# A change to a kernel

A Trainium2 kernel in raw Bass. Each change is traced through the code before it is run; then its result is given, and at the end why.

## The inputs

From the reference program:

~~~python
D_MODEL = 1024
BATCH = 1
SEQ = 128
DEPTH = 1
DEC_BATCH = 1
DEC_SEQ = 512
PAST_LEN = 128
GRID_W = 64
BRANCH_WIDTH = 512
N_BRANCH = 3
A_DK = 128
A_DV = 128
A_HEADS = BRANCH_WIDTH // A_DV
A_CHUNK = 16
B_WIDTH = BRANCH_WIDTH
HY_BANDS = 16
HY_EMB = 1 + 2 * HY_BANDS
HY_FFN = 64
C_HEAD_DIM = 64
C_HEADS = BRANCH_WIDTH // C_HEAD_DIM
C_WIDTH = BRANCH_WIDTH
C_DECAY_LORA = 64
C_AAA_LORA = 64
C_GATE_LORA = 128
A_COLS = 3 * A_HEADS * A_DK + A_HEADS * A_DV + BRANCH_WIDTH
B_COLS = 3 * B_WIDTH
C_COLS = 3 * C_WIDTH + 2 * C_DECAY_LORA + 2 * C_AAA_LORA + C_GATE_LORA
IN_COLS = A_COLS + B_COLS + C_COLS + N_BRANCH * D_MODEL
P_HEADS = 8
P_NKEYS = 128
P_EXPERTS = P_NKEYS * P_NKEYS
P_TOPK = 16
P_KEY_DIM = 128
P_BLOCK = 128
EPS = 1e-6
RWKV_GN_EPS = 64e-5
kernel_name = 'hybrid_flow_prefix_trunk_step'
~~~

The reference program's inputs, by name, type and shape:

~~~text
x_prompt: float32 [1, 128, 1024]
x_sample: float32 [1, 512, 1024]
state_hgrn: float32 [1, 1, 2, 4, 128, 128]
state_rwkv: float32 [1, 1, 2, 8, 64, 64]
c: float32 [1, 1024]
c_ctx: float32 [1024]
w_ada: float32 [1, 1024, 6144]
b_ada: float32 [1, 6144]
norm1: float32 [1, 1024]
norm2: float32 [1, 1024]
w_in: float32 [1, 1024, 9088]
hgrn_lb_logits: float32 [2, 1, 512]
hgrn_norm: float32 [1, 128]
hy_conv_w: float32 [1, 3, 1536]
hy_conv_b: float32 [1, 1536]
hy_w1: float32 [1, 33, 64]
hy_b1: float32 [1, 64]
hy_freq1: float32 [1, 64]
hy_w2: float32 [1, 64, 64]
hy_b2: float32 [1, 64]
hy_freq2: float32 [1, 64]
hy_w3: float32 [1, 64, 1024]
hy_delta: float32 [1, 512]
hy_bias: float32 [1, 512]
rw_mu: float32 [1, 1920]
rw_w0: float32 [1, 2, 512]
rw_w2: float32 [1, 2, 64, 512]
rw_a0: float32 [1, 2, 512]
rw_a2: float32 [1, 2, 64, 512]
rw_g2: float32 [1, 128, 512]
rw_kk: float32 [1, 512]
rw_ka: float32 [1, 512]
rw_rk: float32 [1, 8, 64]
rw_ln_g: float32 [1, 512]
rw_ln_b: float32 [1, 512]
w_branch: float32 [1, 3, 512, 1024]
w_out: float32 [1, 1024, 1024]
p_wq: float32 [1, 1024, 1024]
p_key1: float32 [1, 128, 64]
p_key2: float32 [1, 128, 64]
p_u: float32 [1, 16384, 1024]
p_v: float32 [1, 16384, 1024]
final_norm: float32 [1024]
~~~

## The kernel

This version passes the check below. Parts that the changes do not touch are left out, as marked.

~~~python
import math
from contextlib import ExitStack
import numpy as np
import concourse.bass as bass
from concourse import mybir
F32 = mybir.dt.float32
I32 = mybir.dt.int32
U32 = mybir.dt.uint32
ALU = mybir.AluOpType
ACT = mybir.ActivationFunctionType
AX = mybir.AxisListType.X
P = 128
D = 1024
KD = D // P
LP, LS = 128, 512
T = LP + LS
NCH = T // P
HALF = T // 2
# ... lines 19 to 30 left out
HEADS_P, NKEYS, TOPK = 8, 128, 16
# ... lines 32 to 57 left out
    return K.nc.scalar.activation(out, x, ACT.Ln, scale=scale, bias=K.eps[:, col:col + 1])
def rsqrt_exp(K, out):
    return K.nc.scalar.activation(out, out, ACT.Exp, scale=-0.5)
class Order:
    def __init__(self, sem):
        self.sem, self.n = sem, 0
# ... lines 64 to 68 left out
    def sem(self, name):
        self.taken.append(self.nc.alloc_semaphore(name))
        return self.taken[-1]
# ... lines 72 to 79 left out
    def __init__(self, nc, ctx, K, A, name, chunks, bufs, ps=None):
        self.nc, self.K, self.A, self.chunks, self.bufs = nc, K, A, chunks, bufs
# ... lines 82 to 88 left out
        self.w_in = [K.sem(f"{name}_w_in{i}") for i in range(bufs)]
# ... lines 90 to 109 left out
    def take(self, act, i):
        act.wait_ge(self.used, i + 1)
        self.nc.scalar.activation(self.rows[:, i], self.ps_r[:], ACT.Copy).then_inc(self.row_taken, 1)
    def turn(self, pe, half):
        pe.wait_ge(self.row_taken, 2 * half + 2)
        if half:
            pe.wait_ge(self.mod_done, half)
        for i in range(2 * half, 2 * half + 2):
            last = self.nc.tensor.transpose(self.ps_t[:, i * P:(i + 1) * P], self.rows[:, i], self.K.ident)
        last.then_inc(self.turned, 1)
    def add(self, dve, half):
        K, n = self.K, self.PER * 2
# ... lines 122 to 128 left out
        K = self.K
# ... lines 130 to 136 left out
        self.nc, self.K, self.A, self.chunks = nc, K, A, chunks
# ... lines 138 to 141 left out
        self.w_in, self.used, self.row_taken, self.turned, self.mod_done, self.cleared = (K.sem(name + x) for x in (
            "_w_in", "_used", "_row_taken", "_turned", "_mod_done", "_cleared"))
# ... lines 144 to 166 left out
    def take(self, act, i):
        act.wait_ge(self.used, 2 * i + 2)
        if i:
            act.wait_ge(self.mod_done, i)
        self.nc.scalar.activation(self.rows[:], self.ps_r, ACT.Copy).then_inc(self.row_taken, 1)
    def turn(self, pe, i):
        pe.wait_ge(self.row_taken, i + 1)
        self.nc.tensor.transpose(self.ps_t, self.rows[:], self.K.ident).then_inc(self.turned, 1)
    def add(self, dve, i):
        K, m = self.K, 4 * self.chunks[i]
# ... lines 177 to 182 left out
        K = self.K
# ... lines 184 to 191 left out
    def __init__(self, nc, ctx, K, A, name, tiles, array="w_in", ring=None, ps=None):
        self.array = array
        self.nc, self.K, self.A, self.tiles = nc, K, A, tiles
# ... lines 195 to 200 left out
        self.w_in = [K.sem(f"{name}_w_in{i}") for i in range(self.RING)]
# ... lines 202 to 223 left out
def halves(ap):
    return ap.rearrange("p (c n) -> p c n", c=2)
# ... lines 226 to 228 left out
def hgrn_stage(nc, K, A):
    with ExitStack() as ctx:
        def sb(name, shape):
            return ctx.enter_context(nc.sbuf_tensor("hg_" + name, shape, F32))
        def sem(name):
            return K.sem("hg_" + name)
# ... lines 235 to 368 left out
        S = sb("S", [P, 3, DK])
# ... lines 370 to 537 left out
                    def gates():
                        link(nc.vector.tensor_scalar(fT[:, g], fT[:, g], K.lb[:, 1, g:g + 1], K.lb[:, 0, g:g + 1],
                                                     ALU.mult, ALU.add))
                        if g >= 2:
                            dve.wait_ge(s_done, NCH * (g - 1))
                        link(nc.vector.tensor_scalar(kT[:, b], fT[:, g].rearrange("p (c t) -> p c t", t=P), -1.0,
                                                     1.0, ALU.mult, ALU.add))
                        nc.vector.tensor_scalar(fT[:, g], fT[:, g], 2.0 ** -63, None, ALU.max).then_inc(f_ready, 1)
# ... lines 546 to 649 left out
def hyena_stage(nc, K, A):
    with ExitStack() as ctx:
        def sb(name, shape):
            return ctx.enter_context(nc.sbuf_tensor("hy_" + name, shape, F32))
        def sem(name):
            return K.sem("hy_" + name)
# ... lines 656 to 662 left out
        scale = sb("scale", [P, 2, KW])
        bias = sb("bias", [P, 2, KW])
        ORDER = list(range(4, 12)) + list(range(4))
        with ExitStack() as c1:
            def tb(name, shape):
                return c1.enter_context(nc.sbuf_tensor("hy_" + name, shape, F32))
# ... lines 669 to 1040 left out
MERGE_ORDER = [(m, b) for m in range(KD) for b in range(3)]
GATES = [G_TILE0 + KD * b + m for m, b in MERGE_ORDER]
class Uses:
# ... lines 1044 to 1047 left out
        self.owner, self.value, self.index = [], [], {}
        self.count = {"v": 0, "s": 0}
    def add(self, key, owner):
        self.index[key] = len(self.owner)
# ... lines 1052 to 1063 left out
    def wait_mm(self, eng, key):
        eng.wait_ge(self.mm_done, self.index[key] + 1)
    def read(self, ins, key):
        ins.then_inc(self.sems[self.owner[self.index[key]]], 1)
def rwkv_stage(nc, K, A, x3, h_tok, keys):
    with ExitStack() as ctx:
        def sb(name, shape):
            return ctx.enter_context(nc.sbuf_tensor("rw_" + name, shape, F32))
        def sem(name):
            return K.sem("rw_" + name)
# ... lines 1074 to 1086 left out
        lo = sb("lo", [P, 3, T])
        w2, a2 = shared(W), shared(W)
# ... lines 1089 to 1095 stand in the diff
        gate_mm, gate_taken, gate_out = sem("gate_mm"), sem("gate_taken"), sem("gate_out")
        emitted = [0]
        def gate_load(sp, i):
            if i >= 2:
                sp.wait_ge(gate_mm, i - 1)
# ... lines 1101 to 1123 stand in the diff
            pr = Projection(nc, c1, K, A, "rw", list(range(A_TILES + B_TILES, G_TILE0)))
            pp = c1.enter_context(nc.sbuf_tensor("rw_pp", [P, 2, LP + 2], F32))
            gp = c1.enter_context(nc.sbuf_tensor("rw_gp", [P, 2, 10, GRID_W + 2], F32))
            side = c1.enter_context(nc.sbuf_tensor("rw_side", [P, 2, LS], F32))
            zeroed, mixed, lo_act, y_out = sem("zeroed"), sem("mixed"), sem("lo_act"), sem("y_out")
            with nc.Block() as block:
                @block.sync
                def _(sp):
                    for i in range(C_TILES):
                        pr.load(sp, i)
                        if i == 3:
                            for b in range(2):
                                sp.dma_start(A["y_scratch"][b], K.yT[b][:]).then_inc(y_out, 16)
                            for t, n in ((w2, "rw_w2"), (a2, "rw_a2")):
# ... lines 1138 to 1149 stand in the diff
                    for i in range(C_TILES):
                        act.wait_ge(pr.proj_done, i + 1)
# ... lines 1152 to 1158 left out
                        nc.scalar.activation(gp[:, b, 1 + r0:9, 1:1 + GRID_W],
                                             o[:, 1].rearrange("p (r c) -> p r c", c=GRID_W),
                                             ACT.Copy).then_inc(pr.proj_taken, 1)
# ... lines 1162 to 1188 left out
        with ExitStack() as c1:
# ... lines 1190 to 1194 left out
            with nc.Block() as block:
# ... lines 1196 to 1200 left out
                def _(pe):
                    for j in range(4):
                        pe.wait_ge(sq_done, j + 1)
                        if j >= 2:
                            pe.wait_ge(ms_done, j - 1)
                        for c in range(2):
# ... lines 1207 to 1213 stand in the diff
                        for j in range(4):
                            last = nc.tensor.transpose(ps_t[:, c % 2, j * P:(j + 1) * P],
# ... lines 1216 to 1218 left out
                def _(act):
# ... lines 1220 to 1222 left out
                    for j in range(4):
                        act.wait_ge(sum_done, j + 1)
                        rsqrt_log(K, halves(sq[:, j]), ps[:, j % 2, :, 0:HALF], 1.0, "unit").then_inc(ms_done, 1)
# ... lines 1226 to 1228 left out
                    for c in range(NCH):
                        act.wait_ge(v_done, c + 1)
                        nc.scalar.activation(v_tok[:, c], ps_t[:, c % 2], ACT.Copy).then_inc(v_taken, 1)
# ... lines 1232 to 1242 left out
        with ExitStack() as c1:
            def wb(name, shape):
                return c1.enter_context(nc.sbuf_tensor("rw_" + name, shape, F32))
# ... lines 1246 to 1258 left out
            D_, D2, U2, D4 = (own[0][:, n] for n in range(4))
# ... lines 1260 to 1299 left out
                return flat(key, NCH * t).rearrange("p (c t) -> p c t", t=t)
# ... lines 1301 to 1314 stand in the diff
                    for t, n in ((mask, "rw_mask"), (bmask, "rw_bmask"), (reset, "reset"), (ident64, "ident64")):
# ... lines 1316 to 1319 left out
                    for w in range(8):
                        for n, i in enumerate(TILES_OF[w]):
# ... lines 1322 to 1324 left out
                            if i + 2 < len(GATES):
                                gate_load(sp, i + 2)
                            gate_store(sp, i)
                    sp.wait_ge(s_ready, 8)
                    sp.dma_start(A["out_rwkv"][7], Sout[:]).then_inc(s_out, 16)
                    sp.wait_ge(s_out, 16 * 8)
                    sp.wait_ge(gate_out, 16 * len(GATES))
                @block.tensor
                def _(pe):
                    pe.wait_ge(ld_in, 32)
                    def product(key, pairs, n=NCH):
# ... lines 1336 to 1340 left out
                    def decays(w):
                        d, j = w // 4, w % 4
                        rows = slice(64 * d, 64 * d + 64)
                        for key, wt, x in (((w, "w"), w2, lo[rows, 0]), ((w, "a"), a2, lo[rows, 1])):
                            use.wait_free(pe, key)
                            o = ring[:, use.slot(key)].rearrange("p (c n) -> p c n", c=2)
                            for c in range(2):
                                last = nc.tensor.matmul(o[:, c, 0:HALF], wt[rows, j * P:(j + 1) * P],
# ... lines 1349 to 1355 stand in the diff
                        pe.wait_ge(ops_ready, w + 1)
                        for key, src in (((w, "bt"), bT), ((w, "kt"), kd)):
                            product(key, lambda o, c: nc.tensor.transpose(o, src[:, c], K.ident))
# ... lines 1359 to 1514 left out
                    def take(key, dst, t=P, rows=slice(0, P)):
                        use.wait_mm(act, key)
                        use.read(nc.scalar.activation(dst[rows], chunks(key, t)[rows], ACT.Copy), key)
# ... lines 1518 to 1702 left out
        with ExitStack() as c1:
            def mb(name, shape):
                return c1.enter_context(nc.sbuf_tensor("mg_" + name, shape, F32))
            RINGW, UNITS = 6, 5
# ... lines 1707 to 1731 left out
            with nc.Block() as block:
                @block.sync
                def _(sp):
                    def weights(n):
                        if n >= RINGW:
                            f = n - RINGW
                            if f < PAIRS:
                                sp.wait_ge(br_mm, f // 2 + 1)
                            elif f < PAIRS + KD:
                                sp.wait_ge(out_mm, f - PAIRS + 1)
                            else:
                                sp.wait_ge(q_mm, f - PAIRS - KD + 1)
                        if n < PAIRS:
                            i = 3 * (2 * (n % 4)) + n // 4
                            ins = sp.dma_start(wpair(n), A["w_branch"][i:i + 4:3].rearrange("a p k n -> p a k n"))
                        elif n < PAIRS + KD:
                            ins = sp.dma_start(w[:, n % RINGW], A["w_out"][n - PAIRS])
                        else:
                            ins = sp.dma_start(w[:, n % RINGW], A["p_wq"][n - PAIRS - KD])
                        ins.then_inc(w_in[n % RINGW], 16)
# ... lines 1752 to 1778 left out
                    def weights(n):
                        pe.wait_ge(w_in[n % RINGW], 16 * (n // RINGW + 1))
# ... lines 1781 to 1834 left out
                    def tokens():
                        pe.wait_ge(shifted, KD)
                        for k in range(KD):
                            last = nc.tensor.transpose(ps[:, TOK + k // 4, (k % 4) * P:(k % 4 + 1) * P], h[:, k], K.ident)
                        last.then_inc(tok_mm, 1)
# ... lines 1840 to 1934 left out
                def _(dve):
# ... lines 1936 to 1961 left out
                    def branch(q):
# ... lines 1963 to 1975 left out
                    def outputs(half):
                        dve.wait_ge(out_mm, 4 * half + 4)
# ... lines 1978 to 2011 left out
                    add_bonus(4)
# ... lines 2013 to 2019 stand in the diff
PER = RING // BATCH
def peer_stage(nc, K, A, x3, h_tok0, keys):
    with ExitStack() as ctx:
        def sb(name, shape, dt=F32):
            return ctx.enter_context(nc.sbuf_tensor("pr_" + name, shape, dt))
        def sem(name):
            return K.sem("pr_" + name)
# ... lines 2027 to 2038 left out
        gate = sb("gate", [P, 3, HEADS_P, TOPK])
# ... lines 2040 to 2044 left out
        RINGW = 4
        w, mg = K.early_w, K.early_gate
# ... lines 2047 to 2060 left out
        w_in = [sem(f"w_in{i}") for i in range(RINGW)]
        g_in = [sem(f"g_in{i}") for i in range(GRING)]
        (s_mm, s_taken, arg_done, exp_done, routed, u_used, dots_done, gelu_done, w_done, diag_done, v_used, y_done,
         y_taken, now_done, slot_free, t_done, added, half_taken, half_t, half_added, half_sq) = (sem(x) for x in (
             "s_mm", "s_taken", "arg_done", "exp_done", "routed", "u_used", "dots_done", "gelu_done", "w_done",
             "diag_done", "v_used", "y_done", "y_taken", "now_done", "slot_free", "t_done", "added", "half_taken",
# ... lines 2067 to 2072 stand in the diff
             "root_done", "scaled", "shifted", "q_mm", "q_taken", "tok_mm", "tok_taken"))
        iota = K.con[:, CCOL["iota"]:CCOL["iota"] + TOPK]
        wpair = lambda n: w[:, n % RINGW].rearrange("p (a k) n -> p a k n", a=2)
        CUTS = [[(0, 1), (1, 3), (3, 5), (5, 8)], [(0, 2), (2, 5), (5, 8)]] + [[(0, HEADS_P)]] * (NCH - 2)
# ... lines 2077 to 2083 left out
        BRANCHES = 3 * KD
        HALVES = 2 * TURNS
        TASKS = {}
        def plan(what, first, at):
            c, h = at[0]
            for x, n in enumerate(at[1]):
                for _ in range(n):
                    TASKS.setdefault((c + (h + x) // HALVES, (h + x) % HALVES), []).append((what, first))
                    first += 1
        plan("branch", EARLY, ((0, 0), [2] * 8))
        plan("out", 0, ((0, 9), [2, 1] * 2 + [2]))
        plan("sums", 0, ((0, 15), [1]))
# ... lines 2096 to 2113 stand in the diff
            n = USERS.index(task)
            if task[0] == "scores":
                last = {}
                for what, i in USERS[max(n - 4, 0):n]:
                    last[what] = max(i, last.get(what, 0))
# ... lines 2119 to 2124 stand in the diff
            return tiles[:, BANK[what, i], 0:GW]
        def tokens(g):
            return slice(LP + GW * g, LP + GW * g + GW)
        def own(g):
            return slice(GW * g, GW * g + GW)
        with nc.Block() as block:
# ... lines 2131 to 2165 stand in the diff
                    sp.dma_start(A["out_y"][:, :, o], x3[:, :, o]).then_inc(fin_out, 16)
                o = slice((NCH - 1) * P, T)
# ... lines 2168 to 2173 left out
            def _(pool):
                moved = [0]
                def turn(c, i, half, order, first):
                    g = i + c * TURNS
                    nc.gpsimd.tensor_copy(now[:, half], experts[:, c % 3, bass.ds(i * RING, RING)]).then_inc(
                        now_done, 1)
                    pool.wait_ge(now_done, order + (moved[0] + 1))
                    for r in range(RING):
                        if not first:
                            pool.wait_ge(v_used, (g - 1) * RING + r + 1)
                            pool.sem_inc(slot_free, 1)
                        nc.gpsimd.indirect_dma_start(
                            out=rows[:, r].rearrange("p u d -> p (u d)"), out_offset=None, in_=A["p_uv"],
                            in_offset=bass.IndirectOffsetOnAxis(ap=now[:, half, r:r + 1], axis=0)).then_inc(
                                rows_in[r], 16)
# ... lines 2189 to 2204 left out
            def _(pe):
                def weights(n):
                    if n >= RINGW:
                        pe.wait_ge(w_in[n % RINGW], 16 * (n // RINGW))
                def free(task):
# ... lines 2210 to 2215 stand in the diff
                            pe.wait_ge(out_taken, i + 1)
                        elif what == "sums":
                            pe.wait_ge(log_done, i + 1)
                        else:
                            pe.wait_ge(q_taken, i + 1)
                def transposes(c, src, done):
                    for k in range(KD):
# ... lines 2223 to 2232 stand in the diff
                            last = nc.tensor.matmul(tile(what, i), wpair(n)[:, j % 2, k], K.yT[b][:, k, tokens(g)],
# ... lines 2234 to 2241 stand in the diff
                        for k in range(KD):
                            last = nc.tensor.matmul(tile(what, i), w[:, n % RINGW, k], hs_[:, k, own(g)],
                                                    start=(k == 0), stop=(k == KD - 1))
                        last.then_inc(out_mm, 1)
                    elif what == "sums":
                        free((what, i))
                        pe.wait_ge(sq_done, KD * (i + 1))
                        for k in range(KD):
                            last = nc.tensor.matmul(tile(what, i), K.ones, sq[:, k, tokens(i)], start=(k == 0),
# ... lines 2251 to 2258 stand in the diff
                        for k in range(KD):
                            last = nc.tensor.matmul(tile(what, i), w[:, n % RINGW, k], hs_[:, k, own(g)],
                                                    start=(k == 0), stop=(k == KD - 1))
                        last.then_inc(q_mm, 1)
# ... lines 2263 to 2269 left out
                def scores(c):
# ... lines 2271 to 2274 left out
                    for h in range(HEADS_P):
                        for a in range(2):
# ... lines 2277 to 2279 left out
                            last.then_inc(s_mm, 1)
# ... lines 2281 to 2283 left out
                def turn(c, i, first, y_of=None, planned=True):
                    g = i + c * TURNS
                    for r in range(RING):
                        if r == RING // 2 and y_of is not None:
                            pe.wait_ge(y_taken, y_of + 1)
                            transposes(y_of, lambda k: y_tok[:, k * P:(k + 1) * P], t_done)
                        if r == RING // 2 and planned:
                            tasks(c, 2 * i)
                        if c == 0 and r in BY_VECTOR:
                            pe.wait_ge(acc_done, 1 + len(BY_VECTOR) * i + BY_VECTOR.index(r) + 1)
                            continue
                        pe.wait_ge(rows_in[r], 16 * (g + 1))
                        pe.wait_ge(diag_done, g * RING + r + 1)
                        for a in range(2):
                            last = nc.tensor.matmul(ps_y[:, c % 2, a], diag[:, r], rows[:, r, 1, a * 512:(a + 1) * 512],
                                                    start=(first and r == 0), stop=False, skip_group_check=True)
                        last.then_inc(v_used, 2 if c == 0 and r - 1 in BY_VECTOR else 1)
                    if planned:
                        tasks(c, 2 * i + 1)
# ... lines 2303 to 2310 left out
                def combine(c):
# ... lines 2312 to 2316 left out
                    if c < 2:
                        for i in range(TURNS):
                            if i:
                                turn(c, i, False)
                            if c and i == 6:
                                final_sums(c - 1)
# ... lines 2323 to 2334 stand in the diff
                    pe.wait_ge(v_used, (c + 1) * SLOTS)
                    if c == 0:
                        for a in range(2):
# ... lines 2338 to 2362 left out
            def _(act):
                def take(c):
                    act.wait_ge(s_mm, 16 * (c + 1))
                    if c:
                        act.wait_ge(routed, parts_to(c - 1))
                    nc.scalar.activation(s[:], ps_s[:].rearrange("p a h n -> p (a h) n"), ACT.Copy).then_inc(s_taken, 1)
                def softmax(part):
                    c, h0, h1 = PARTS[part]
                    act.wait_ge(arg_done, part + 1)
                    nc.scalar.activation(gate[:, c % 3, h0:h1], gate[:, c % 3, h0:h1], ACT.Exp).then_inc(exp_done, 1)
                def weigh(c, i, o):
                    flat_gate = gate[:, c % 3].rearrange("p h k -> p (h k)")
                    for r in range(o.start, o.stop):
                        nc.scalar.activation(weight[:, r:r + 1], flat_gate[:, bass.ds(i * RING + r, 1)], ACT.Copy,
                                             scale=act8[:, r:r + 1]).then_inc(w_done, 1)
                def turn(c, i, first=False, between=None, planned=True):
                    g = i + c * TURNS
                    for b in range(PER):
                        if b == PER // 2 and planned:
                            follow(c, 2 * i)
                        if b == PER // 2 and between is not None:
                            between()
                        o = slice(b * BATCH, (b + 1) * BATCH)
                        act.wait_ge(dots_done, g * PER + (b + 1))
                        nc.scalar.activation(act8[:, o], dot8[:, o], ACT.Gelu_apprx_tanh).then_inc(gelu_done, 1)
                        act.wait_ge(gelu_done, g * PER + (b + 1))
                        weigh(c, i, o)
                        for r in range(o.start, o.stop):
                            act.wait_ge(w_done, g * RING + (r + 1))
                            if not first:
                                act.wait_ge(v_used, (g - 1) * RING + r + 1)
                            nc.scalar.activation(diag[:, r], K.ident, ACT.Copy,
                                                 scale=weight[:, r:r + 1]).then_inc(diag_done, 1)
                    if planned:
                        follow(c, 2 * i + 1)
                def turns(c, first, end):
                    with act.Fori(first, end) as i:
                        turn(c, i, planned=False)
                def last_turn(c):
                    g = TURNS - 1 + c * TURNS
                    for b, o in enumerate(LAST):
# ... lines 2404 to 2407 left out
                        for r in range(o.start, o.stop):
                            act.wait_ge(w_done, g * RING + r + 1)
                            act.wait_ge(v_used, (g - 1) * RING + r + 1)
                            nc.scalar.activation(diag[:, r], K.ident, ACT.Copy,
                                                 scale=weight[:, r:r + 1]).then_inc(diag_done, 1)
                def take_y(c):
# ... lines 2414 to 2416 left out
                    nc.scalar.activation(y_tok[:].rearrange("p (a n) -> p a n", a=2), ps_y[:, c % 2],
                                         ACT.Copy).then_inc(y_taken, 1)
                def take_tok(c):
                    act.wait_ge(tok_mm, c)
                    nc.scalar.activation(h_tok[c % 2].rearrange("p (a n) -> p a n", a=2), ps_y[:, c % 2],
                                         ACT.Copy).then_inc(tok_taken, 1)
                def open_gate(i):
# ... lines 2424 to 2435 stand in the diff
                                sq_done, 1)
                        elif what == "q":
                            g, h = divmod(x, KD)
                            act.wait_ge(q_mm, x + 1)
                            nc.scalar.activation(q_s[:, h, tokens(g)], tile("q", x), ACT.Copy).then_inc(q_taken, 1)
                        elif what == "sums":
                            act.wait_ge(sum_done, x + 1)
                            rsqrt_log(K, rstd[:], tile("sums", x), 1.0 / D, "rms").then_inc(log_done, 1)
# ... lines 2444 to 2455 left out
                for i in range(TURNS):
                    def between(i=i):
# ... lines 2458 to 2463 left out
                def final_squares(c):
                    act.wait_ge(added, c + 1)
                    if c:
                        act.wait_ge(fin_sum, c)
                    nc.scalar.activation(sq_f, x3[:, :, c * P:(c + 1) * P], ACT.Square).then_inc(fin_sq, 1)
# ... lines 2469 to 2475 left out
                def last_y(c):
                    act.wait_ge(y_done, c + 1)
                    act.wait_ge(t_done, c)
                    for a in range(2):
                        o = slice(a * 512, a * 512 + 512)
                        nc.scalar.activation(y_tok[:, o], ps_y[:, c % 2, a], ACT.Copy).then_inc(half_taken, 1)
# ... lines 2482 to 2487 left out
                for i in range(TURNS):
                    def between(i=i):
# ... lines 2490 to 2498 left out
                    if i == 3:
                        final_squares(0)
                    if i == 9:
                        final_root(0)
                for c in range(2, NCH):
# ... lines 2504 to 2516 stand in the diff
                        turn(c, TURNS - 1, between=lambda: softmax(PART_AT[c + 1, 0]), planned=False)
# ... lines 2518 to 2521 left out
            def _(dve):
# ... lines 2523 to 2585 left out
                def gates(part):
                    c, h0, h1 = PARTS[part]
                    dve.wait_ge(exp_done, part + 1)
                    g, z = gate[:, c % 3, h0:h1], zsum[:, h0:h1]
                    link(nc.vector.tensor_reduce(z, g, AX, ALU.add))
                    link(nc.vector.reciprocal(z, z))
                    link(nc.vector.tensor_tensor(g, g, bc(z.unsqueeze(2), [P, h1 - h0, TOPK]), ALU.mult))
                def turn(c, i, part=None, after_batch=None):
# ... lines 2594 to 2616 left out
                def last_turn(c):
                    g = TURNS - 1 + c * TURNS
                    for b, o in enumerate(LAST):
                        for r in range(o.start, o.stop):
                            dve.wait_ge(rows_in[r], 16 * (g + 1))
                            nc.vector.tensor_tensor_reduce(out=rows[:, r, 0], in0=rows[:, r, 0], in1=h_tok[c % 2],
                                                           scale=1.0, scalar=0.0, op0=ALU.mult, op1=ALU.add,
# ... lines 2624 to 2655 left out
                def branch(i):
# ... lines 2657 to 2661 left out
                    nc.vector.scalar_tensor_tensor(out=dst, in0=mg[:, i % GRING], scalar=1.0, in1=tile("branch", i),
                                                   op0=ALU.add, op1=ALU.mult).then_inc(br_taken, 1)
                    if b:
                        dve.wait_ge(br_taken, i + 1)
# ... lines 2666 to 2669 left out
                def follow(c, h):
                    for what, x in TASKS.get(back(c, h, 1), []):
                        if what == "branch":
                            branch(x)
                        elif what == "out":
                            g, k = divmod(x, KD)
                            dve.wait_ge(out_mm, x + 1)
# ... lines 2677 to 2698 left out
                for i in range(EARLY):
                    branch(i)
# ... lines 2701 to 2707 stand in the diff
                    for i in range(TURNS):
                        def after_batch(b, c=c, i=i):
# ... lines 2710 to 2733 left out
def build(nc, A):
    with ExitStack() as ctx:
        K = Kern()
        def sb(name, shape, dt=F32):
            return ctx.enter_context(nc.sbuf_tensor(name, shape, dt))
        K.par = sb("par", [P, NPAR])
        K.con = sb("con", [P, NCONST])
        K.mod = sb("mod", [P, 48, 2])
        K.gain = sb("gain", [P, 2, KD, 2])
        K.lb = sb("lb", [P, 3, 8])
        K.eps = sb("eps", [P, len(EPSILONS)])
        K.silu = sb("silu", [P, KD * 2])
        K.half = sb("half", [P, KD])
        K.hT = sb("hT", [P, KD, T])
        K.nc, K.taken = nc, []
        K.dve = Order(nc.alloc_semaphore("dve_order"))
        K.ident = K.con[:, CCOL["ident"]:CCOL["ident"] + P]
        K.ones = K.con[:, CCOL["ones"]:CCOL["ones"] + P]
        K.blk64 = K.con[:, CCOL["blk64"]:CCOL["blk64"] + P]
        with ExitStack() as c2:
            K.Y = c2.enter_context(nc.sbuf_tensor("yT", [P, 3, 4, T], F32))
            K.yT = [K.Y[:, b] for b in range(3)]
            with nc.sbuf_tensor("raw", [P, HY_AHEAD - 8, T], F32) as K.raw, \
                    nc.sbuf_tensor("gT", [P, 4, T], F32) as K.gT:
# ... lines 2758 to 2802 left out
    for d, before in enumerate((r < c, r > c)):
# ... lines 2804 to 2838 left out
    w_in = g["w_in"][0]
# ... lines 2840 to 2845 left out
        "w_in": tiles,
# ... lines 2847 to 2877 left out
    A = {k: nc.dram_tensor("in_" + k, v.shape, mybir.dt.from_np(v.dtype), kind="ExternalInput").ap()
         for k, v in arrays.items()}
    for k, s in OUTS.items():
        A[k] = nc.dram_tensor(k, s, F32, kind="ExternalOutput").ap()
    for k, s in SCRATCH.items():
        A[k] = nc.dram_tensor(k, s, F32, kind="Internal").ap()
# ... lines 2884 to 2889 left out
~~~

## The check

Each version is built for the chip and then run in the instruction-level simulator with its race detector on. The run must end, and the outputs must be finite and agree with the reference within bounds. A version can fail by a data race, a semaphore race, a deadlock, NaN or inf, wrong values, a read of memory that it has not written, or a refusal by the build. The simulator fills memory that was never written with NaN and refuses most reads of bytes that still belong to an earlier tile.

## Change 1, to the kernel above

~~~diff
--- before.py
+++ after.py
@@ -1089,7 +1089,7 @@
         omka = sb("omka", [P, 4])
         ld_in = sem("ld_in")
         gates_ctx = ctx.enter_context(ExitStack())
-        gate = gates_ctx.enter_context(nc.sbuf_tensor("rw_gate", [P, T], F32))
+        gate = gates_ctx.enter_context(nc.sbuf_tensor("rw_gate", [P, 2, TRUNK], F32))
         gate_w = gates_ctx.enter_context(nc.sbuf_tensor("rw_gate_w", [P, 2, KD, P], F32))
         gate_ps = gates_ctx.enter_context(nc.psum_tensor("rw_gate_ps", [P, 2, 512], F32))
         gate_w_in = [sem(f"gate_w_in{i}") for i in range(2)]
@@ -1101,23 +1101,22 @@
             sp.dma_start(gate_w[:, i % 2], A["w_in"][GATES[i]]).then_inc(gate_w_in[i % 2], 16)
         def gate_store(sp, i):
             sp.wait_ge(gate_taken, i + 1)
-            sp.dma_start(A["gate_scratch"][i], gate[:]).then_inc(gate_out, 16)
+            sp.dma_start(A["gate_scratch"][i][:, 0:TRUNK], gate[:, i % 2]).then_inc(gate_out, 16)
         def take_gate(act, i):
             act.wait_ge(gate_mm, i + 1)
-            if i:
-                act.wait_ge(gate_out, 16 * i)
-            nc.scalar.activation(halves(gate[:]), gate_ps[:, :, 0:HALF], ACT.Copy).then_inc(gate_taken, 1)
+            if i >= 2:
+                act.wait_ge(gate_out, 16 * (i - 1))
+            nc.scalar.activation(gate[:, i % 2], gate_ps[:, i % 2, 0:TRUNK], ACT.Copy).then_inc(gate_taken, 1)
         def gates(pe, count):
             for _ in range(count):
-                i, n = divmod(emitted[0], 2 * KD)
-                k, c = n // 2, n % 2
-                if n == 0:
+                i, k = divmod(emitted[0], KD)
+                if k == 0:
                     pe.wait_ge(gate_w_in[i % 2], 16 * (i // 2 + 1))
-                    if i:
-                        pe.wait_ge(gate_taken, i)
-                last = nc.tensor.matmul(gate_ps[:, c, 0:HALF], gate_w[:, i % 2, k],
-                                        K.hT[:, k, c * HALF:(c + 1) * HALF], start=(k == 0), stop=(k == KD - 1))
-                if n == 2 * KD - 1:
+                    if i >= 2:
+                        pe.wait_ge(gate_taken, i - 1)
+                last = nc.tensor.matmul(gate_ps[:, i % 2, 0:TRUNK], gate_w[:, i % 2, k], K.hT[:, k, 0:TRUNK],
+                                        start=(k == 0), stop=(k == KD - 1))
+                if k == KD - 1:
                     last.then_inc(gate_mm, 1)
                 emitted[0] += 1
         with ExitStack() as c1:
@@ -1138,12 +1137,14 @@
                                 sp.dma_start(t[:], A[n]).then_inc(ld_in, 16)
                     for i in range(2):
                         gate_load(sp, i)
-                    sp.wait_ge(y_out, 32)
+                    sp.dma_start(A["gate_scratch"][0:KD, :, TRUNK:T].rearrange("k p t -> p k t"),
+                                 K.hT[:, :, TRUNK:T]).then_inc(y_out, 16)
+                    sp.wait_ge(y_out, 48)
                 @block.tensor
                 def _(pe):
                     for i in range(C_TILES):
                         pr.mm(pe, i)
-                    gates(pe, 12)
+                    gates(pe, 9)
                 @block.scalar
                 def _(act):
                     act.wait_ge(zeroed, 1)
@@ -1207,7 +1208,7 @@
                             last = nc.tensor.matmul(ps[:, j % 2, c, 0:HALF], K.blk64,
                                                     sq[:, j, c * HALF:(c + 1) * HALF], start=True, stop=True)
                         last.then_inc(sum_done, 1)
-                    gates(pe, 4)
+                    gates(pe, 3)
                     for c in range(NCH):
                         if c >= 2:
                             pe.wait_ge(v_taken, c - 1)
@@ -1301,14 +1302,17 @@
             POOL = [("D", c) for c in range(NCH)] + [(x, hh) for x in ("X0", "C0", "C1") for hh in range(2)]
             def pool_count(w, name, part):
                 return len(POOL) * w + POOL.index((name, part)) + 1
-            AFTER_SYS = 4
-            IN_STEPS = {"D2": 2, "D4": 2, "T": 3, "W0": 2, "W1": 2, "W2": 2}
-            PER_PAIR = 3 * 2 * KD
+            AFTER_SYS = 3
+            IN_STEPS = {"D2": 1, "D4": 1, "T": 1, "W0": 1, "W1": 1, "W2": 1}
+            PER_PAIR = 3 * KD
             IN_SCAN = PER_PAIR - NCH - AFTER_SYS - sum(IN_STEPS.values())
             TILES_OF = [range(3 * w + 2, min(3 * w + 5, len(GATES))) for w in range(8)]
             def scan_share(w, point):
-                units = IN_SCAN if w < 7 else 2 * KD
-                return units * (point + 1) // (3 * NCH) - units * point // (3 * NCH)
+                units = IN_SCAN if w < 7 else KD
+                if point % 3 == 1:
+                    return 0
+                n = 2 * (point // 3) + point % 3 // 2
+                return units * (n + 1) // (2 * NCH) - units * n // (2 * NCH)
             with nc.Block() as block:
                 @block.sync
                 def _(sp):
@@ -1349,7 +1353,7 @@
                                                         x[:, c * HALF:(c + 1) * HALF], start=True, stop=True)
                             last.then_inc(use.mm_done, 1)
                     decays(0)
-                    gates(pe, 4 * KD - emitted[0])
+                    gates(pe, 2 * KD - emitted[0])
                     for w in range(8):
                         d, j = w // 4, w % 4
                         AR = AR_[:, w % 2]
@@ -2013,7 +2017,7 @@
                     finish(4)
 PAIRS = 3 * KD // 2
 GROUPS, GW, GRING = 2, 2 * P, 8
-LOADS = PAIRS + 2 * KD
+TRUNK = LP + GW
 RING = 8
 TURNS = SLOTS // RING
 BATCH = 2
@@ -2067,6 +2071,7 @@
              "half_t", "half_added", "half_sq"))
         (acc_done, fin_sq, fin_sum, fin_log, fin_root, fin_scaled, fin_out) = (sem("f_" + x) for x in (
             "acc_done", "fin_sq", "fin_sum", "fin_log", "fin_root", "fin_scaled", "fin_out"))
+        gt_mm, h_in = sem("gt_mm"), sem("h_in")
         (gated, br_mm, br_taken, summed, out_mm, out_taken, sq_done, sum_done, log_done, root_done, scaled, shifted,
          q_mm, q_taken, tok_mm, tok_taken) = (sem("m_" + x) for x in (
              "gated", "br_mm", "br_taken", "summed", "out_mm", "out_taken", "sq_done", "sum_done", "log_done",
@@ -2096,18 +2101,26 @@
         plan("q", 0, ((0, 18), [2] * 4))
         plan("tok", 1, ((0, 22), [1]))
         plan("scores", 1, ((0, 23), [1]))
+        plan("gate", BRANCHES, ((0, 24), [1] * 8))
+        plan("branch", BRANCHES, ((0, 25), [1] * 7))
         plan("tok", 2, ((1, 4), [1]))
-        plan("branch", BRANCHES, ((1, 0), [1, 2] * 6))
+        plan("gate", BRANCHES + 8, ((1, 0), [1, 1, 0] * 4))
+        plan("branch", BRANCHES + 7, ((1, 0), [1, 0, 1] * 4))
         plan("scores", 2, ((1, 12), [1]))
-        plan("branch", BRANCHES + 18, ((1, 14), [2, 1] * 2))
-        plan("out", KD, ((1, 19), [1] * KD))
-        plan("sums", 1, ((1, 28), [1]))
-        plan("q", KD, ((1, 31), [2, 2, 1, 2, 1]))
-        plan("tok", 3, ((2, 5), [1]))
-        plan("scores", 3, ((2, 6), [1]))
+        plan("gate", BRANCHES + 16, ((1, 14), [1, 0, 1, 1, 0, 1, 1, 0, 1, 1, 0, 1]))
+        plan("branch", BRANCHES + 15, ((1, 14), [1, 1, 0, 1, 1, 0, 1, 1, 0, 1, 1, 0, 1]))
+        plan("out", KD, ((1, 29), [1] * KD))
+        plan("sums", 1, ((2, 6), [1]))
+        plan("tok", 3, ((2, 9), [1]))
+        plan("q", KD, ((2, 9), [2, 2, 2, 2]))
+        plan("scores", 3, ((2, 13), [1]))
         BY_VECTOR = (2, 6)
         USERS = [("scores", 0)] + [("branch", i) for i in range(EARLY)] + [
             task for at in sorted(TASKS) for task in TASKS[at] if task[0] != "tok"] + [("scores", 4)]
+        USES = [task for task in USERS if task[0] in ("gate", "branch", "out", "q")]
+        LOADED = [task for task in USES if task[0] != "branch" or task[1] % 2 == 0]
+        load_of = lambda what, i: LOADED.index((what, i - i % 2 if what == "branch" else i))
+        FIRST_G1 = LOADED.index(("q", 0))
         since = lambda n: n - max(m for m in range(n) if USERS[m][0] == "scores") - 1
         BANK = {task: since(n) % 4 for n, task in enumerate(USERS) if task[0] != "scores"}
         def before(task):
@@ -2119,6 +2132,8 @@
                 return list(last.items())
             back = since(n)
             return [USERS[n - 4] if back >= 4 else USERS[n - back - 1]]
+        def h_later(k):
+            return K.Y[:, 2, k, 0:GW] if k < 4 else K.Y[:].rearrange("p b k t -> p (b k) t")[:, 2 * k - 8:2 * k - 6, 0:P]
         def back(c, h, n):
             return (c, h - n) if h >= n else (c - 1, h - n + HALVES)
         def tile(what, i):
@@ -2131,35 +2146,42 @@
             @block.sync
             def _(sp):
                 def weights(n):
-                    g, m = divmod(n - RINGW, LOADS)
-                    if m < PAIRS:
-                        sp.wait_ge(br_mm, BRANCHES * g + 2 * m + 2)
-                    elif m < PAIRS + KD:
-                        sp.wait_ge(out_mm, KD * g + m - PAIRS + 1)
+                    what, i = LOADED[n - RINGW]
+                    if what == "gate":
+                        sp.wait_ge(gt_mm, i - BRANCHES + 1)
+                    elif what == "branch":
+                        sp.wait_ge(br_mm, i + 2)
+                    elif what == "out":
+                        sp.wait_ge(out_mm, i + 1)
                     else:
-                        sp.wait_ge(q_mm, KD * g + m - PAIRS - KD + 1)
-                    m = n % LOADS
-                    if m < PAIRS:
-                        ins = sp.dma_start(wpair(n), A["w_branch"][2 * m:2 * m + 2].rearrange("a p k n -> p a k n"))
-                    elif m < PAIRS + KD:
-                        ins = sp.dma_start(w[:, n % RINGW], A["w_out"][m - PAIRS])
+                        sp.wait_ge(q_mm, i + 1)
+                    what, i = LOADED[n]
+                    if what == "gate":
+                        ins = sp.dma_start(w[:, n % RINGW], A["w_in"][GATES[i - BRANCHES]])
+                    elif what == "branch":
+                        m = i % BRANCHES
+                        ins = sp.dma_start(wpair(n), A["w_branch"][m:m + 2].rearrange("a p k n -> p a k n"))
+                    elif what == "out":
+                        ins = sp.dma_start(w[:, n % RINGW], A["w_out"][i % KD])
                     else:
-                        ins = sp.dma_start(w[:, n % RINGW], A["p_wq"][m - PAIRS - KD])
+                        ins = sp.dma_start(w[:, n % RINGW], A["p_wq"][i % KD])
                     ins.then_inc(w_in[n % RINGW], 16)
                 def gate(i):
-                    g, m = divmod(i, BRANCHES)
                     sp.wait_ge(br_taken, i - GRING + 1)
-                    sp.dma_start(mg[:, i % GRING], A["gate_scratch"][m][:, tokens(g)]).then_inc(g_in[i % GRING], 16)
-                for g in range(GROUPS):
-                    for m in range(LOADS):
-                        if LOADS * g + m >= RINGW:
-                            weights(LOADS * g + m)
-                        if RINGW <= m < PAIRS:
-                            gate(BRANCHES * g + 2 * m)
-                            gate(BRANCHES * g + 2 * m + 1)
-                        elif g == 0 and m >= LOADS - RINGW:
-                            gate(BRANCHES + 2 * (m - LOADS + RINGW))
-                            gate(BRANCHES + 2 * (m - LOADS + RINGW) + 1)
+                    sp.dma_start(mg[:, i % GRING], A["gate_scratch"][i][:, tokens(0)]).then_inc(g_in[i % GRING], 16)
+                for n in range(RINGW, len(LOADED)):
+                    weights(n)
+                    if n < PAIRS:
+                        gate(2 * n)
+                        gate(2 * n + 1)
+                    elif n == FIRST_G1:
+                        sp.wait_ge(s_mm, 2 * HEADS_P)
+                        sp.wait_ge(br_mm, BRANCHES)
+                        for k in range(KD):
+                            src = A["gate_scratch"][k][:, TRUNK:T]
+                            if k >= 4:
+                                src = src.rearrange("p (a t) -> p a t", a=2)
+                            sp.dma_start(h_later(k), src).then_inc(h_in, 16)
                 for c in range(NCH - 1):
                     sp.wait_ge(fin_scaled, c + 1)
                     o = slice(c * P, (c + 1) * P)
@@ -2210,6 +2232,8 @@
                     for what, i in before(task):
                         if what == "scores":
                             pe.wait_ge(s_taken, i + 1)
+                        elif what == "gate":
+                            pe.wait_ge(gated, i + 1)
                         elif what == "branch":
                             pe.wait_ge(br_taken, i + 1)
                         elif what == "out":
@@ -2223,10 +2247,21 @@
                         last = nc.tensor.transpose(ps_y[:, c % 2, k // 4, (k % 4) * P:(k % 4 + 1) * P], src(k), K.ident)
                     last.then_inc(done, 1)
                 def task(what, i):
-                    if what == "branch":
+                    if what == "gate":
+                        n = load_of(what, i)
+                        weights(n)
+                        pe.wait_ge(h_in, 16 * KD)
+                        free((what, i))
+                        for k in range(KD):
+                            out, x = tile(what, i), h_later(k)
+                            if k >= 4:
+                                out = out.rearrange("p (a t) -> p a t", a=2)
+                            last = nc.tensor.matmul(out, w[:, n % RINGW, k], x, start=(k == 0), stop=(k == KD - 1))
+                        last.then_inc(gt_mm, 1)
+                    elif what == "branch":
                         g, j = divmod(i, BRANCHES)
                         m, b = MERGE_ORDER[j]
-                        n = LOADS * g + j // 2
+                        n = load_of(what, i)
                         weights(n)
                         free((what, i))
                         for k in range(KW):
@@ -2234,8 +2269,7 @@
                                                     start=(k == 0), stop=(k == KW - 1))
                         last.then_inc(br_mm, 1)
                     elif what == "out":
-                        g, x = divmod(i, KD)
-                        n = LOADS * g + PAIRS + x
+                        g, n = i // KD, load_of(what, i)
                         pe.wait_ge(summed, BRANCHES * (g + 1))
                         weights(n)
                         free((what, i))
@@ -2251,8 +2285,7 @@
                                                     stop=(k == KD - 1))
                         last.then_inc(sum_done, 1)
                     elif what == "q":
-                        g, x = divmod(i, KD)
-                        n = LOADS * g + PAIRS + KD + x
+                        g, n = i // KD, load_of(what, i)
                         pe.wait_ge(shifted, KD * (g + 1))
                         weights(n)
                         free((what, i))
@@ -2323,12 +2356,14 @@
                     else:
                         if c == 3:
                             scores(4)
-                        for i in range(1, 4):
+                        plain = 3 if c > 2 else 7
+                        for i in range(1, plain):
                             turn(c, i, False)
-                            if c == 3 and i == 2:
-                                task("tok", 4)
-                        with pe.Fori(4, 7) as i:
-                            turn(c, i, False, planned=False)
+                        if c == 3:
+                            task("tok", 4)
+                        if plain < 7:
+                            with pe.Fori(plain, 7) as i:
+                                turn(c, i, False, planned=False)
                         final_sums(c - 1)
                         with pe.Fori(7, TURNS) as i:
                             turn(c, i, False, planned=False)
@@ -2424,12 +2459,18 @@
                     if i >= GRING:
                         act.wait_ge(g_in[i % GRING], 16 * (i // GRING))
                     nc.scalar.activation(mg[:, i % GRING], mg[:, i % GRING], ACT.Tanh, scale=0.5).then_inc(gated, 1)
+                def take_gate(i):
+                    act.wait_ge(gt_mm, i - BRANCHES + 1)
+                    act.wait_ge(br_taken, i - GRING + 1)
+                    nc.scalar.activation(mg[:, i % GRING], tile("gate", i), ACT.Tanh, scale=0.5).then_inc(gated, 1)
                 def follow(c, h):
                     for what, x in TASKS.get((c, h), []):
-                        if what == "branch":
+                        if what == "branch" and x < BRANCHES:
                             open_gate(x)
                     for what, x in TASKS.get(back(c, h, 1), []):
-                        if what == "out":
+                        if what == "gate":
+                            take_gate(x)
+                        elif what == "out":
                             g, k = divmod(x, KD)
                             act.wait_ge(out_taken, x + 1)
                             nc.scalar.activation(sq[:, k, tokens(g)], x3[:, k, tokens(g)], ACT.Square).then_inc(
@@ -2504,13 +2545,19 @@
                     turn(c, 0, between=lambda: take_y(c - 1))
                     turn(c, 1, between=(lambda: take(c + 1)) if c == 3 else None)
                     turn(c, 2)
-                    if c + 1 < NCH:
-                        take_tok(c + 1)
-                    final_squares(c - 1)
-                    turn(c, 3)
                     if c == 2:
-                        take(c + 1)
-                    turns(c, 4, 10)
+                        turn(c, 3)
+                        turn(c, 4)
+                        turn(c, 5, between=lambda: take_tok(3))
+                        final_squares(c - 1)
+                        turn(c, 6)
+                        turn(c, 7, between=lambda: take(3))
+                        turns(c, 8, 10)
+                    else:
+                        if c == 3:
+                            take_tok(c + 1)
+                        final_squares(c - 1)
+                        turns(c, 3, 10)
                     final_root(c - 1)
                     turns(c, 10, TURNS - 1)
                     if c + 1 < NCH:
@@ -2701,7 +2748,7 @@
                     if i % 2 == 0:
                         soon[i // 2][1]()
                 ROUTING = {0: [(1, 0, 4), (2, 4, 20), (3, 20, 36), (4, 50, 62)],
-                           1: [(5, 0, 10), (6, 10, 22), (7, 26, 60)], 2: [(8, 16, 60)], 3: [(9, 6, 60)]}
+                           1: [(5, 0, 10), (6, 10, 22), (7, 26, 60)], 2: [(8, 31, 62)], 3: [(9, 6, 60)]}
                 for c in range(NCH - 1):
                     if c:
                         dve.wait_ge(tok_taken, c)
~~~

### Trace

**Step 1, hunks in order.**
- `gate` becomes `[P, 2, TRUNK]`, a two-slot ring. `gate_store`, `take_gate` and `gates` use slot and PSUM bank `i % 2`, and `gate_out` waits drop from `16 * i` to `16 * (i - 1)`.
- Block one of the RWKV stage stores `K.hT[:, :, TRUNK:T]` to `gate_scratch[0:KD]`; `y_out` goes to 48. The counts passed to `gates` change.
- `AFTER_SYS`, `IN_STEPS`, `PER_PAIR` and `scan_share` are rescaled. `LOADS` gives way to `TRUNK`.
- The peer stage gains `gt_mm`, `h_in`, "gate" tasks, a new plan, `LOADED`, `load_of` and `h_later`.
- SP loads follow `LOADED`; `h_in` DMAs write into `K.Y`.
- PE gains the gate task; c = 2 is unrolled to turn 6. ACT gains `take_gate`, and its c = 2 order changes. `ROUTING[2]` becomes (8,31,62).

**Step 2, gate unit counts.** There are 24 gates of 8 matmuls, 192 in all. Before the pair loop: 9 + 3 + 4 = 16. `IN_SCAN` = 24 - 5 - 3 - 6 = 10, so each of pairs 0 to 6 emits 24 and the last emits 8: 16 + 168 + 8 = 192. In `scan_share`, points with remainder 1 give 0, and n runs 0 to 9 over the rest, so the shares sum to `units`. The counts agree, provided the unprinted callers use these constants as their names suggest.

**Step 3, PSUM banks of the ring.** Is a bank rewritten before ACT reads it? Gate 2 on bank 0 waits `gate_taken` >= 1, gate 3 waits 2, gate 23 waits 22. ACT reads gate i after `gate_mm` >= i + 1. PE on one bank and ACT on the other do not collide. `pe.wait_ge(gate_taken, i - 1)` closes this.

**Step 4, the `gate_out` wait.** The lines:
`sp.wait_ge(gate_taken, i + 1)`, then the store with `.then_inc(gate_out, 16)`;
`if i >= 2: act.wait_ge(gate_out, 16 * (i - 1))`.
Which stores can be in flight when take i waits? Take 4, into slot 0, needs store 2 landed and waits for 48, meant as stores 0, 1 and 2. Take 3 has already executed on ACT, having waited only for 32 (stores 0 and 1). Its `gate_taken` = 4 lets SP issue store 3, and nothing orders that after store 2 lands. SP's printed sequence is `gate_load(sp, i + 2)`, which waits `gate_mm`, then `gate_store(sp, i)`; neither waits `gate_out`.

So stores 2 and 3 may both be feeding one semaphore. From 32, the value 48 can be reached by a mixture of the two, or by store 3 first. The Trainium skill's DMA page states that completion is not FIFO per issuing engine and that two DMAs in flight on one semaphore let a wait pass before the earlier has landed. The DMA into `gate_scratch[2]` could then still be reading slot 0 while ACT writes it.

Before the change, take i waited for `16 * i`, every store so far, so only one was in flight. The pattern recurs to the last trip: take 23 waits 352 while stores 21 and 22 overlap. Lines 1316 to 1319 and 1322 to 1324 are left out; no printed line supplies the missing wait.

**Step 5, the other new DMA counts.** `y_out` receives three stores and is waited at 48, the full total. `h_in` receives eight DMAs and is waited at `16 * KD` = 128, also full. `w_in` and `g_in` stay one semaphore per slot. These are sound, unlike `gate_out`, which has one semaphore for two slots.

**Step 6, the stored h.** `TRUNK` = 128 + 256 = 384, and 640 - 384 = 256 columns. The gate stores write columns 0 to 383 and the h store 384 to 639: disjoint. `hT` was already being read in this block by the gate matmuls. Group 0 gate reads use columns 128 to 383, which are written.

**Step 7, `h_later` bytes.** For k < 4: branch 2, columns 0 to 255. For k = 4 to 7: flat rows 0 to 7 in pairs, columns 0 to 127. Columns 128 to 255 of branch 2 are operands of group 0 branch matmuls; `sp.wait_ge(br_mm, BRANCHES)` covers them. `sp.wait_ge(s_mm, 2 * HEADS_P)` covers the 16 products of `scores(0)`. Group 1 branch operands start at column 384. Whether other tensors alias these bytes is in left-out lines. The `[P, 2, 128]` operand keeps partitions in dim 0 and matches the rearranged output.

**Step 8, plan order.** Gates 24 to 31 sit at halves (0,24) to (0,31) and branches 24 to 30 at (0,25) on. In c = 1, branch 31 is at 0, 32 at 2, 33 at 3; gates 32, 33 and 34 at 0, 1 and 3. Later, gate 40 at 14 and branch 40 at 15; gate 47 at 25 and branch 47 at 26. Every gate precedes its branch. `out` starts at 29, after DVE's branch 47 at 27.

**Step 9, load ring.** Group 0 gives 12 pairs, 8 out and 8 q, so `FIRST_G1` = 20 and gate 24 is load 28, waiting `q_mm` >= 5. Load 30 is pair 24, and load 34 waits `br_mm` >= 26, met at half 26 before gate 28's use. Gate prefetch for n = 4 to 11 covers gates 8 to 23. Consistent.

**Step 10, deadlock around scores.** Gate 24 at (0,24) waits `s_taken` >= 2, so ACT must run `take(1)` before `follow(0,25)`. The take's place is left out; routing part 4 begins at batch 50, turn 12, which suggests it does. `take_gate` waits `br_taken` for i - 8, a branch with an older gate: no cycle. For c = 2, scores(3) is at half 13 and `take(3)` in turn 7, before routing batch 31. `take_tok(3)` in turn 5 follows tok at half 9, and `final_squares(1)` comes after it. DVE's follow in c = 2 is left out.

**Step 11, weighing.** The peer rewrite closes where printed. The riskiest place is `act.wait_ge(gate_out, 16 * (i - 1))`: two unordered stores can meet it. It is a semaphore race first, and the write to `gate` is left unordered as a consequence. The surrounding code keeps a semaphore per ring slot elsewhere. A semaphore race is forecast, with doubt only over whether the detector treats stores of one queue as ordered.

Verdict before the run: it fails with a semaphore race (chance of passing: 30 in 100).

### Result

The version failed with a semaphore race.

~~~text
SemaphoreRace: Activation (I-9666) waits for semaphore $106 rw_gate_out >= 32, which can be met by SP (I-4795) (incremented it to 32) and also by SP (I-4799) (incremented it to 48): on hardware the wait may pass after either.
~~~

## Trying a fix

Step 4 found this one trip later: `rw_gate_out >= 32` is take 3's `16 * (i - 1)`; the increment to 48 belongs to store 2. Store i must wait for `16 * i`, covering every trip, keeping both slots and leaving the final count valid.

~~~diff
--- before.py
+++ after.py
@@ -1102,4 +1102,6 @@
         def gate_store(sp, i):
             sp.wait_ge(gate_taken, i + 1)
+            if i:
+                sp.wait_ge(gate_out, 16 * i)
             sp.dma_start(A["gate_scratch"][i][:, 0:TRUNK], gate[:, i % 2]).then_inc(gate_out, 16)
         def take_gate(act, i):
~~~

With the wait, store i - 1 starts only after stores 0 to i - 2 have landed, so its increment follows all those that take i counts. Each store waits only for earlier transfers, so no cycle arises, and the total of 24 stores is unchanged. No semaphore or space is added. The remaining risk is a fault in the peer rewrite, such as aliasing of `K.Y` in left-out lines, that the first fault hid. Chance of passing: 77 in 100.

The patched version passed the check.

The run confirms that the added `sp.wait_ge(gate_out, 16 * i)` ends the race and that the new peer plan passes this check; the version was not run on a chip. It orders more than is needed: a store from one slot waits for the store from the other. Given up is the overlap of two stores, and SP's later work stands behind that wait. The two gate slots stay.

## Why change 1 failed

By the Trainium skill's DMA page, completion is not FIFO per issuing engine, so two DMAs in flight on one semaphore can satisfy a wait early. Before the change, `16 * i` covered every earlier store, so two were never in flight together. By that page a chip can be harmed: ACT could overwrite `gate[:, 1]` while store 1 still reads it, leaving wrong gates in `gate_scratch[1]` (not run).

The trace in hindsight. Step 4 decided it: two stores feeding one count. Two readings in it are false. The first is "having waited only for 32 (stores 0 and 1)". That 32 can itself be met with store 2's help, so take 3 already fails, one trip before the case that the step traced. The second is "or by store 3 first": both stores cover 128 partitions and run on the same 16 engines, and on each engine the later increment lands after the earlier store's write, so on a chip only the mixture, with some engines ahead of others, meets the wait early. The numbers recounted elsewhere (192 units, 384 columns, load 28, 352 for take 23) hold. Step 11's doubt is settled: the checker does not treat these stores as ordered. The patched version keeps one semaphore for both slots, so the fault that step 5 repeats lay in the missing order, not in the sharing alone. Steps 2, 4, 7 and 10 leaned partly on left-out lines; for step 4 the message settles it. Why take 2's wait for 16 is not the one named is not printed either.

To carry over. When a wait on a DMA count is relaxed so that it no longer counts every transfer issued, as when a single buffer becomes a two-slot ring, check for each transfer that the wait does not count whether its increment is ordered after the wait or after the increments that the wait counts. If neither holds, give each slot its own semaphore or let each store wait for the one before.
